# A change to a kernel

A Trainium2 kernel in raw Bass. Each change is traced through the code before it is run; then its result is given, and at the end why.

## The inputs

From the reference program:

~~~python
D_MODEL = 1024
BATCH = 1
SEQ = 256
DEPTH = 2
MEM_LEN = 256
HEAD_DIM = 128
A_HEADS = 8
B_HEADS = 8
A_WIDTH = A_HEADS * HEAD_DIM
B_WIDTH = B_HEADS * HEAD_DIM
EVEN_WIDTH = A_WIDTH + B_WIDTH
EVEN_IN = 3 * A_WIDTH + 3 * B_WIDTH + EVEN_WIDTH
C_WIDTH = D_MODEL
C_BLOCKS = 8
C_BLOCK_DIM = C_WIDTH // C_BLOCKS
CONV_WIDTH = 4
RG_C = 8.0
D_HEADS = 8
D_WIDTH = D_HEADS * HEAD_DIM
ODD_WIDTH = C_WIDTH + D_WIDTH
ODD_IN = C_WIDTH + 3 * D_WIDTH + ODD_WIDTH
HGRN_CHUNK = 32
RET_CHUNK = 64
MOBA_BLOCK = 256
MOBA_TOPK = 3
MOBA_QCHUNK = 16
ROPE_THETA = 500000.0
ROPE_DIM = HEAD_DIM // 4
RET_THETA = 10000.0
XA_HEADS = 4
XA_HEAD_DIM = 128
XA_WIDTH = XA_HEADS * XA_HEAD_DIM
N_EVEN = (DEPTH + 1) // 2
N_ODD = DEPTH // 2
EPS = 1e-6
kernel_name = 'hybrid_hgrn2_moba_rglru_retention'
~~~

The reference program's inputs, by name, type and shape:

~~~text
x: float32 [1, 256, 1024]
mem: float32 [1, 256, 1024]
positions: int32 [1, 256]
hgrn_lb_logits: float32 [3, 1024]
ev_norm: float32 [1, 1024]
ev_w_in: float32 [1, 1024, 8192]
ev_hgrn_gain: float32 [1, 1024]
ev_w_out: float32 [1, 2048, 1024]
od_norm: float32 [1, 1024]
od_w_in: float32 [1, 1024, 6144]
od_conv_w: float32 [1, 4, 1024]
od_conv_b: float32 [1, 1024]
od_rg_wa: float32 [1, 8, 128, 128]
od_rg_ba: float32 [1, 1024]
od_rg_wx: float32 [1, 8, 128, 128]
od_rg_bx: float32 [1, 1024]
od_rg_lambda: float32 [1, 1024]
od_ret_gain: float32 [1, 1024]
od_ret_bias: float32 [1, 1024]
od_w_out: float32 [1, 2048, 1024]
xa_norm: float32 [2, 1024]
xa_mem_norm: float32 [2, 1024]
xa_wq: float32 [2, 1024, 512]
xa_wkv: float32 [2, 1024, 1024]
xa_wo: float32 [2, 512, 1024]
final_norm: float32 [1024]
~~~

## The kernel

This version passes the check below. Parts that the changes do not touch are left out, as marked.

~~~python
from contextlib import ExitStack
import numpy as np
import concourse.bass as bass
from concourse import mybir
F32 = mybir.dt.float32
F32R = mybir.dt.float32r
I32 = mybir.dt.int32
ALU = mybir.AluOpType
ACT = mybir.ActivationFunctionType
AX_X = mybir.AxisListType.X
P = 128
S = 256
D = 1024
KC = D // P
T = S // P
# ... lines 16 to 28 left out
PARAM_ROWS = [("ev_norm", 8), ("hgrn_lb_logits", 24), ("ev_hgrn_gain", 8), ("od_norm", 8), ("od_conv_w", 32),
              ("od_conv_b", 8), ("od_rg_ba", 8), ("od_rg_bx", 8), ("od_rg_lambda", 8), ("od_ret_gain", 8),
              ("od_ret_bias", 8), ("xa_norm", 16), ("xa_mem_norm", 16)]
PARAM_AT, N_ROWS = {}, 0
for _name, _rows in PARAM_ROWS:
    PARAM_AT[_name] = N_ROWS
    N_ROWS += _rows
C_INV_RET, C_INV_MOBA, C_SIGN_RET, C_SIGN_MOBA, C_LOG_G, N_CONST = 0, 1, 2, 3, 4, 12
SLABS = []
for _g in range(2):
    SLABS += [("A", "f", "F", _g), ("A", "q", "F", _g), ("A", "i", "T", _g), ("A", "z", "F", _g)]
for _g in range(2):
    SLABS += [("B", "q", "F", _g), ("B", "k", "F", _g), ("B", "v", "T", _g), ("B", "z", "F", _g)]
SLABS += [("OUT0", (0, 0), "T", 0), ("OUT0", (0, 1), "T", 0), ("OUT0", (1, 0), "T", 0), ("OUT0", (1, 1), "T", 0)]
SLABS += [("XA0", "k", "F", 0), ("XA0", "q", "F", 0), ("XA0", "v", "T", 0), ("XA0", "o", "W", 0), ("XA1", "k", "F", 0)]
for _g in range(2):
    SLABS += [("C", "x", "F", _g), ("C", "z", "F", _g)]
for _g in range(2):
    SLABS += [("D", "q", "F", _g), ("D", "k", "F", _g), ("D", "v", "T", _g), ("D", "z", "F", _g)]
SLABS += [("OUT1", (0, 0), "T", 0), ("OUT1", (0, 1), "T", 0), ("OUT1", (1, 0), "T", 0), ("OUT1", (1, 1), "T", 0)]
SLABS += [("XA1", "v", "T", 0), ("XA1", "q", "F", 0), ("XA1", "o", "W", 0)]
NSLAB = len(SLABS)
def slab(stage, part, g=0):
    return [n for n, s in enumerate(SLABS) if s[0] == stage and s[1] == part and s[3] == g][0]
# ... lines 53 to 60 left out
def hybrid_trunk(nc, I, out):
    with ExitStack() as ctx:
        def sb(name, shape, dt=F32):
            return ctx.enter_context(nc.sbuf_tensor(name, shape, dt))
        def sem(name):
            return ctx.enter_context(nc.semaphore(name))
# ... lines 67 to 69 left out
        xT_hi = sb("xT_hi", [P, KC, S], F32R)
        xT_lo = sb("xT_lo", [P, KC, S], F32R)
        y_hi = sb("y_hi", [P, 2 * KC, S], F32R)
        y_lo = sb("y_lo", [P, 2 * KC, S], F32R)
        x_sb = sb("x_residual", [P, T, D])
        memT = sb("memT", [P, KC, S])
        W = sb("work", [P, 6, 1024])
        v_sb = sb("v_rows", [P, T, 512])
        zs = sb("z_silu", [P, 4, S])
        att = sb("att", [P, 4, S])
        kend_rows = sb("kend_rows", [P, T, 4, P])
        states = sb("states", [P, 4, NCH - 1, P])
        prm_rows = sb("prm_rows", [P, 2, P])
# ... lines 83 to 91 left out
        dist = sb("dist", [P, 3 * P])
        dmask = sb("dmask", [P, 4, 3 * P])
        trig = sb("trig", [P, 4, S])
# ... lines 95 to 100 stand in the diff
        rg_w = states_row[:, 0:2048].rearrange("p (m h c) -> p m h c", m=4, h=4)
# ... lines 102 to 108 stand in the diff
        w_landed = [sem(f"w_landed{i}") for i in range(2)]
        hi_ready = sem("hi_ready")
        lo_ready = sem("lo_ready")
# ... lines 112 to 118 stand in the diff
        pos_landed = sem("pos_landed")
        rg_landed = [sem(f"rg_landed{g}") for g in range(2)]
        fgain_landed = sem("fgain_landed")
# ... lines 122 to 133 left out
        sumsq = sem("sumsq")
# ... lines 135 to 137 left out
        turned = sem("turned")
# ... lines 139 to 186 left out
        root_ready = sem("root_ready")
        h_ready = sem("h_ready")
# ... lines 189 to 197 stand in the diff
            c = PARAM_AT[name] + k
            return prm[:, c:c + 1]
        def dram_slab(n):
            stage, part, kind, g = SLABS[n]
            if stage in ("A", "B"):
                col = {"A": "qfi", "B": "qkv"}[stage].find(part) * D + 3 * D * (stage == "B")
                if part == "z":
                    col = 6 * D + D * (stage == "B")
                return I["ev_w_in"][0][:, col + 512 * g:col + 512 * g + 512].rearrange("(k p) n -> p k n", p=P)
            if stage in ("C", "D"):
                col = {"x": 0, "q": D, "k": 2 * D, "v": 3 * D, "z": 4 * D + D * (stage == "D")}[part]
                return I["od_w_in"][0][:, col + 512 * g:col + 512 * g + 512].rearrange("(k p) n -> p k n", p=P)
            if stage in ("OUT0", "OUT1"):
                w = I["ev_w_out" if stage == "OUT0" else "od_w_out"][0]
                kh, c = part
                return w[D * kh:D * kh + D, 512 * c:512 * c + 512].rearrange("(k p) n -> p k n", p=P)
            layer = int(stage[2])
            if part == "q":
                return I["xa_wq"][layer].rearrange("(k p) n -> p k n", p=P)
            if part in "kv":
                c = 512 * (part == "v")
                return I["xa_wkv"][layer][:, c:c + 512].rearrange("(k p) n -> p k n", p=P)
            return I["xa_wo"][layer].rearrange("(k p) n -> p k n", p=P)
        def raw_quarter(n, q):
            kind = SLABS[n][2]
            r = raw[:, n % 2, :]
            if kind == "F":
                return r.rearrange("p (k c) -> p k c", k=KC)[:, :, P * q:P * q + P]
            if kind == "T":
                return r.rearrange("p (k c) -> p k c", k=KC)[:, 2 * q:2 * q + 2, :]
            return r.rearrange("p (k c) -> p k c", k=4)[:, 2 * (q % 2):2 * (q % 2) + 2,
                                                        512 * (q // 2):512 * (q // 2) + 512]
        def ring_quarter(ring, n, q):
            return ring[:, q, :].rearrange("p (k c) -> p k c", k=KC if SLABS[n][2] == "F" else 2)
# ... lines 232 to 235 left out
        def filled(eng, n, u, half=0):
            kind = SLABS[n][2]
            eng.wait_ge(quarter_used, 4 * n + (2 * u + 2 if kind == "F" else 2 * half + 2 if kind == "W" else 4))
# ... lines 239 to 243 left out
        @block.sync
        def _(sp):
# ... lines 246 to 251 stand in the diff
                if n >= 2:
                    sp.wait_ge(lo_ready, 4 * (n - 1))
                if n == slab("B", "z", 0):
                    sp.dma_start(mem_rows, I["mem"][0].rearrange("(t p) d -> p t d", p=P)).then_inc(mem_landed, 16)
                if n == slab("C", "x", 0):
                    for m, name in enumerate(("od_rg_wa", "od_rg_wx")):
                        for g in range(2):
                            sp.dma_start(rg_w[:, 2 * g + m], I[name][0][4 * g:4 * g + 4].rearrange(
# ... lines 260 to 271 stand in the diff
        @block.gpsimd
        def _(pool):
# ... lines 274 to 312 left out
            def chunk_ends(g):
                pool.wait_ge(b_ready, g + 1)
                bc = wview(2).rearrange("p (c s) -> p c s", s=HGRN_CHUNK)
                pool.tensor_tensor(wview(5).rearrange("p (c s) -> p c s", s=HGRN_CHUNK),
# ... lines 317 to 320 left out
                pool.tensor_tensor(wview(1), wview(1), wview(5), ALU.mult).then_inc(kend_ready, 1)
# ... lines 322 to 335 left out
            rg_products(1)
            for i in range(5, 8):
# ... lines 338 to 351 stand in the diff
                    return
                if q == 0:
                    act.wait_ge(w_landed[n % 2], 16 * (n // 2 + 1))
                if n >= 1:
                    act.wait_ge(quarter_used, 4 * (n - 1) + q + 1)
                act.activation(ring_quarter(w_hi, n, q), raw_quarter(n, q), ACT.Copy).then_inc(hi_ready, 1)
            def square_half(i, src, c):
                if i and c == 0:
                    act.wait_ge(inv_ready, i)
                for t in range(T):
                    act.drain()
                    last = act.activation(junk[:, 0:512], src[:, t, 512 * c:512 * c + 512], ACT.Square,
# ... lines 364 to 370 stand in the diff
                for k in range(KC):
                    if k % 2 == 0:
                        act.wait_ge(turned, j0 + k // 2 + 1)
                    act.activation(xT_hi[:, k, :], head[k // 2][:, S * (k % 2):S * (k % 2) + S], ACT.Copy,
                                   scale=param(gain, gk + k)).then_inc(xT_hi_ready, 1)
            def mn_high(layer):
                for k in range(KC):
                    act.activation(y_hi[:, k, :], memT[:, k, :], ACT.Copy,
                                   scale=param("xa_mem_norm", KC * layer + k)).then_inc(mn_hi_ready, 1)
# ... lines 380 to 389 left out
            def copy_bank(n, u, dst, s):
                filled(act, n, u)
                act.activation(dst, bank(n, u)[:], ACT.Copy).then_inc(s, 1)
                act.drain().then_inc(free_of(n, u), 1)
            def v_rows(n):
                for t in range(T):
                    copy_bank(n, t, v_sb[:, t, :], v_ready)
            def y_high(i):
                G = i % 4
                act.wait_ge(y_ready, i + 1)
                act.activation(y_hi[:, 4 * G:4 * G + 4, :], y_src(i), ACT.Copy).then_inc(y_hi_ready, 1)
# ... lines 401 to 415 stand in the diff
            act.activation(soft[:, 2, :], soft[:, 1, :], ACT.Exp, scale=-1.0).then_inc(soft_exp, 1)
            def squares_a(g):
                for u in range(2):
                    act.wait_ge(o_psum, 2 * g + u + 1)
                    act.activation(W[:, 5, 512 * u:512 * u + 512], head[u][:], ACT.Square).then_inc(o_square, 1)
            def rstd_a(g):
                for u in range(2):
                    act.wait_ge(ms_psum, 2 * g + u + 1)
                    act.activation(W[:, 5, 512 * u:512 * u + 512], head[2 + u][:], ACT.Ln, bias=st[:, 60:61])
                act.drain()
                act.activation(wview(5), wview(5), ACT.Exp, scale=-0.5).then_inc(o_rstd, 1)
            def stage_a(g):
                f, q, i, z = (slab("A", c, g) for c in "fqiz")
                ahead(f, 0)
                if g:
                    silu(slab("A", "z", 0))
# ... lines 432 to 452 left out
                act.activation(wview(0), wview(0), ACT.Ln).then_inc(lnf_ready, 1)
# ... lines 454 to 458 left out
                act.activation(wview(3), wview(2), ACT.Exp).then_inc(exps_ready, 1)
                act.activation(wview(0), wview(2), ACT.Exp, scale=-1.0).then_inc(exps_ready, 1)
                ahead(i, 1)
                act.wait_ge(bend_ready, g + 1)
                act.activation(wview(5), wview(5), ACT.Exp).then_inc(eend_ready, 1)
# ... lines 464 to 467 left out
                for u in range(2):
                    act.wait_ge(kend_turned, 2 * g + u + 1)
                    act.activation(kend_rows[:, u, :, :].rearrange("p h d -> p (h d)"), head[2 + u][:], ACT.Copy
# ... lines 471 to 474 left out
            def softmax_exp(i, h, moba):
                act.wait_ge(row_max, i)
                for t in range(T):
                    if moba:
                        pr = wview(2, 2)[:, 384 * h + 128 * t:384 * h + 128 + 256 * t]
                    else:
                        pr = wview(2, 2)[:, 512 * h + 256 * t:512 * h + 256 * t + 256]
                    c = 2 * h + t
                    src = pr if moba else head[h][:, 256 * t:256 * t + 256]
                    act.activation(pr, src, ACT.Exp, bias=st[:, 24 + c:25 + c], scale=SCALE,
                                   accum_out=st[:, 32 + c:33 + c]).then_inc(probs, 1)
            def stage_b(g):
                q, k, v, z = (slab("B", c, g) for c in "qkvz")
                ahead(q, 0)
                silu(slab("A", "z", 1) if g == 0 else slab("B", "z", 0))
# ... lines 490 to 503 left out
                else:
                    act.wait_ge(mem_landed, 16)
                    square_half(1, mem_rows, 0)
                    square_half(1, mem_rows, 1)
# ... lines 508 to 513 stand in the diff
                    y_high(1)
                ahead(v, 0)
                copy_bank(k, 1, W[:, 1, 512:1024], k_rows)
                ahead(v, 1)
                ahead(v, 2)
                if g:
                    for j in range(4):
                        act.wait_ge(turned, 4 + j + 1)
                        act.activation(memT[:, 2 * j:2 * j + 2, :], head[j][:].rearrange("p (k t) -> p k t", k=2),
                                       ACT.Copy).then_inc(memT_ready, 1)
# ... lines 524 to 533 left out
            def turned_probs(i, h, cols):
                act.wait_ge(probs_turned, i)
                act.activation(wview(4, 2)[:, cols * h:cols * h + cols], head[h][:, 0:cols], ACT.Copy
                               ).then_inc(probsT_ready, 1)
            def cross(layer):
                X = f"XA{layer}"
                nk, nq, nv, no = (slab(X, c) for c in "kqvo")
# ... lines 541 to 552 left out
                xT_high(1 + 2 * layer, 8 + 8 * layer, "xa_norm", KC * layer)
                ahead(nq, 0)
# ... lines 555 to 558 left out
                act.preload_act_table(ACT.Exp)
                def query(h):
                    act.wait_ge(quarter_used, 4 * nq + h + 1)
                    act.activation(blocks(0)[:, h, :], bank(nq, h % 2, h // 2)[:, 0:S], ACT.Copy).then_inc(q_rows, 1)
                    act.drain().then_inc(free_of(nq, h % 2, h // 2), 1)
                for h in range(4):
                    if h < 3:
                        ahead(nq, h + 1)
                    query(h)
# ... lines 568 to 574 stand in the diff
                softmax_exp(base + 8, 3, False)
                if layer == 0:
                    ahead(nxt, 2)
                    turned_probs(8 + 1, 0, 512)
                    turned_probs(8 + 2, 1, 512)
                    ahead(nxt, 3)
                    v_rows(nv)
                    turned_probs(8 + 3, 2, 512)
                    turned_probs(8 + 4, 3, 512)
# ... lines 584 to 594 stand in the diff
            def out_stage(name, layer, i):
                n = slab(name, (0, 0))
                ahead(n, 0)
                silu(slab("B" if layer == 0 else "D", "z", 1))
# ... lines 599 to 614 left out
                mn_high(layer)
# ... lines 616 to 620 left out
                square_half(i, x_sb, 0)
                ahead(n + 3, 2)
                ahead(n + 3, 3)
            def wo_stage(no, i, ahead_too):
# ... lines 625 to 630 stand in the diff
            stage_a(0)
            stage_a(1)
            stage_b(0)
            for h in range(4):
                turned_probs(h + 1, h, 384)
            stage_b(1)
            out_stage("OUT0", 0, 2)
# ... lines 638 to 645 stand in the diff
            ahead(n, 2)
            copy_bank(n, 0, kx[:, 0:2, :].rearrange("p h t -> p (h t)"), k_rows)
            ahead(n, 3)
            xT_high(2, 12, "od_norm", 0)
            def silu_of_c(g):
                silu(slab("C", "z", g))
# ... lines 652 to 659 left out
            def decays(g):
                act.preload_act_table(ACT.Exp)
                act.drain()
                act.wait_ge(soft_ready, 1)
                for h in range(4):
                    act.activation(blocks(5)[:, h, :], blocks(3)[:, h, :], ACT.Exp,
                                   scale=soft[:, 7, 4 * g + h:4 * g + h + 1])
            def tanhs(g):
                act.drain()
                for h in range(4):
                    last = act.activation(blocks(3)[:, h, :], blocks(3)[:, h, :], ACT.Tanh,
                                          scale=soft[:, 6, 4 * g + h:4 * g + h + 1])
                last.then_inc(decay_ready, 1)
            def root_c(g):
                act.wait_ge(one_minus, g + 1)
                act.activation(wview(3), wview(3), ACT.Sqrt).then_inc(root_ready, 1)
            def stage_c(g):
                cx, z = slab("C", "x", g), slab("C", "z", g)
                cxp = wview(0, 2)[:, 0:4 * (S + 3)].rearrange("p (h t) -> p h t", h=4)
                def rows(u):
                    filled(act, cx, u)
                    if g:
                        act.wait_ge(xf_ready, 2 * g)
                    act.activation(cxp[:, 2 * u:2 * u + 2, 3:S + 3], bank(cx, u)[:].rearrange("p (h t) -> p h t", h=2),
                                   ACT.Copy).then_inc(cx_ready, 1)
                    act.drain().then_inc(free_of(cx, u), 1)
                ahead(cx, 0)
# ... lines 687 to 689 left out
                else:
                    n = slab("XA1", "k")
                    copy_bank(n, 1, kx[:, 2:4, :].rearrange("p h t -> p (h t)"), k_rows)
                ahead(cx, 1)
                if g:
# ... lines 695 to 708 stand in the diff
                ahead(z, 3)
                gate(g, 0)
            def rstd_d(g):
                for u in range(2):
                    act.wait_ge(ms_psum, 4 + 2 * g + u + 1)
                    act.activation(W[:, 4, 512 * u:512 * u + 512], head[u][:], ACT.Ln, bias=st[:, 60:61])
                act.drain()
                act.activation(wview(4), wview(4), ACT.Exp, scale=-0.5).then_inc(o_rstd, 1)
            def dm(g, h):
# ... lines 718 to 720 left out
                act.activation(dmask[:, h, :], dist[:], ACT.Exp, scale=const[:, C_LOG_G + i:C_LOG_G + i + 1],
                               bias=st[:, 61:62]).then_inc(dmask_ready, 1)
            def stage_d(g):
                q, k, v, z = (slab("D", c, g) for c in "qkvz")
# ... lines 725 to 733 left out
                else:
                    silu(slab("D", "z", 0))
# ... lines 736 to 763 left out
                for u in range(2):
                    act.wait_ge(o_psum, 10 + 2 * g + u + 1)
                    act.activation(W[:, 4, 512 * u:512 * u + 512], head[u][:], ACT.Copy).then_inc(o_copied, 1)
                ahead(z, 3)
                for u in range(2):
                    act.wait_ge(cen_psum, 2 * g + u + 1)
                    act.activation(W[:, 5, 512 * u:512 * u + 512], head[2 + u][:], ACT.Square).then_inc(o_square, 1)
                act.preload_act_table_set("natural_log_exp_and_others")
            stage_c(0)
            stage_c(1)
            stage_d(0)
# ... lines 775 to 786 stand in the diff
                n, q = divmod(4 * n + q + 3, 4)
                if n >= NSLAB:
                    return
                dve.wait_ge(hi_ready, 4 * n + q + 1)
                dve.tensor_tensor(ring_quarter(w_lo, n, q), raw_quarter(n, q),
                                  ring_quarter(w_hi, n, q).bitcast(F32), ALU.subtract).then_inc(lo_ready, 1)
            def rstd(i):
                dve.wait_ge(sumsq, 2 * (i + 1))
                dve.tensor_tensor(st[:, 4:6], st[:, 0:2], st[:, 2:4], ALU.add)
                dve.drain()
                dve.tensor_scalar(st[:, 4:6], st[:, 4:6], 1.0 / D, EPS, ALU.mult, ALU.add)
                dve.drain()
                dve.reciprocal(st[:, 4:6], st[:, 4:6]).then_inc(inv_ready, 1)
                dve.wait_ge(rstd_ready, i + 1)
            def norm_rows(i, src, dst):
                rstd(i)
                for c in range(2):
                    for t in range(T):
                        last = dve.tensor_scalar(dst[:, t, 512 * c:512 * c + 512], src[:, t, 512 * c:512 * c + 512],
                                                 st[:, 6 + t:7 + t], None, ALU.mult)
                    last.then_inc(normed, 1)
            def xT_low(i, gain, gk):
                for k in range(KC):
                    dve.wait_ge(xT_hi_ready, KC * i + k - k % 2 + 2)
# ... lines 811 to 813 left out
            def mn_low(layer, use, ks):
                for k in ks:
                    dve.wait_ge(mn_hi_ready, KC * use + k + 1)
                    dve.scalar_tensor_tensor(out=y_lo[:, k, :], in0=memT[:, k, :],
                                             scalar=param("xa_mem_norm", KC * layer + k),
                                             in1=y_hi[:, k, :].bitcast(F32),
                                             op0=ALU.mult, op1=ALU.subtract).then_inc(mn_lo_ready, 1)
            def add_turn(n, c, half=0):
                for t in range(T):
                    filled(dve, n, t, half)
                    dve.tensor_tensor(x_sb[:, t, 512 * c:512 * c + 512], bank(n, t, half)[:],
                                      x_sb[:, t, 512 * c:512 * c + 512], ALU.add).then_inc(x_added, 1)
                dve.drain().then_inc(free_of(n, 0, half), 1)
# ... lines 827 to 837 stand in the diff
            dve.drain()
            dve.tensor_tensor(lbp[:, 3, :], lbp[:, 3, :], lg[:, 2, :], ALU.max)
# ... lines 840 to 843 left out
            lam = prm[:, PARAM_AT["od_rg_lambda"]:PARAM_AT["od_rg_lambda"] + KC]
# ... lines 845 to 857 left out
            def angles():
                pos = W[:, 3, S:2 * S]
                ang = trig
                kk = wview(4).rearrange("p (a t) -> p a t", a=4)[:, 0:2, :]
# ... lines 862 to 936 left out
            def stage_a(g):
                f, q, i, z = (slab("A", c, g) for c in "fqiz")
# ... lines 939 to 950 left out
                dve.tensor_scalar(wview(1), wview(0), -1.0, 1.0, ALU.mult, ALU.add).then_inc(f_ready, 1)
# ... lines 952 to 961 left out
                dve.tensor_tensor_scan(wview(2), scan_mask[:], wview(0), 0.0, ALU.mult, ALU.add).then_inc(b_ready, 1)
# ... lines 963 to 965 left out
                dve.tensor_tensor(wview(0), wview(1), wview(0), ALU.mult).then_inc(kinv_ready, 1)
# ... lines 967 to 977 left out
                for h in range(4):
                    dve.wait_ge(att_psum, 2 * g + h // 2 + 1)
                    for t in range(T):
# ... lines 981 to 1006 left out
            def softmax_max(i, h, moba):
                dve.wait_ge(scores, i)
                if moba:
                    for t in range(T):
                        c = 2 * h + t
                        a, b = 128 * t, 128 + 256 * t
                        sc = wview(2, 2)[:, 384 * h + a:384 * h + b]
                        dve.tensor_tensor_reduce(out=sc, in0=head[h][:, a:b], in1=causal[:, a:b], scale=1.0,
                                                 scalar=3 * NEG, op0=ALU.add, op1=ALU.max,
                                                 accum_out=st[:, 16 + c:17 + c])
                else:
                    dve.tensor_reduce(st[:, 16 + 2 * h:18 + 2 * h], head[h][:].rearrange("p (t k) -> p t k", t=2),
                                      AX_X, ALU.max)
                dve.drain()
                dve.tensor_scalar(st[:, 24 + 2 * h:26 + 2 * h], st[:, 16 + 2 * h:18 + 2 * h], -SCALE, None, ALU.mult
                                  ).then_inc(row_max, 2)
            def softmax_norm(i, h, moba):
                dve.wait_ge(probs, i)
                dve.reciprocal(st[:, 40 + 2 * h:42 + 2 * h], st[:, 32 + 2 * h:34 + 2 * h])
                dve.drain()
                for t in range(T):
                    c = 40 + 2 * h + t
                    pr = (wview(2, 2)[:, 384 * h + 128 * t:384 * h + 128 + 256 * t] if moba else
                          wview(2, 2)[:, 512 * h + 256 * t:512 * h + 256 * t + 256])
                    last = dve.tensor_scalar(pr, pr, st[:, c:c + 1], None, ALU.mult)
# ... lines 1032 to 1039 left out
            def stage_b(g):
                q, k, v, z = (slab("B", c, g) for c in "qkvz")
# ... lines 1042 to 1047 left out
                if g:
                    gated_b(0)
                ahead(k, 0)
# ... lines 1051 to 1060 stand in the diff
                rope_moba(1, k_rows, k_ready, 2 * g + 2)
                ahead(v, 2)
                ahead(v, 3)
                ahead(z, 0)
# ... lines 1065 to 1078 left out
            def cross(layer):
                X = f"XA{layer}"
                nk, nq, nv, no = (slab(X, c) for c in "kqvo")
# ... lines 1082 to 1085 left out
                norm_rows(2 + 2 * layer, x_sb, W[:, 0:2, :])
                for q in range(1, 4):
                    ahead(first, q)
                xT_low(1 + 2 * layer, "xa_norm", KC * layer)
                ahead(nq, 0)
                ahead(nq, 1)
                ahead(nq, 2)
                softmax_max(8 + 4 * layer + 1, 0, False)
# ... lines 1094 to 1100 stand in the diff
                if layer == 0:
                    ahead(nq + 1, 1)
                softmax_norm(base + 6, 2, False)
                softmax_norm(base + 8, 3, False)
# ... lines 1105 to 1110 stand in the diff
                    dve.tensor_tensor(y_lo[:, KC + 2 * u:KC + 2 * u + 2, :],
                                      head[u][:].rearrange("p (h t) -> p h t", h=2),
                                      y_hi[:, KC + 2 * u:KC + 2 * u + 2, :].bitcast(F32), ALU.subtract
                                      ).then_inc(y_lo_ready, 1)
            def out_stage(name, layer, use):
                n = slab(name, (0, 0))
# ... lines 1117 to 1127 left out
                mn_low(layer, use, range(0, 4))
                ahead(n + 2, 1)
                mn_low(layer, use, range(4, 8))
# ... lines 1131 to 1140 left out
            stage_b(1)
            out_stage("OUT0", 0, 0)
            cross(0)
# ... lines 1144 to 1152 stand in the diff
            for q in range(1, 4):
                ahead(n, q)
            xT_low(2, "od_norm", 0)
            def conv(g, u):
                cxp = wview(0, 2)[:, 0:4 * (S + 3)].rearrange("p (h t) -> p h t", h=4)
                xf = y_src(4 + g)
                dve.wait_ge(cx_ready, 2 * g + u + 1)
                dve.drain()
                for h in (2 * u, 2 * u + 1):
                    dve.tensor_scalar(xf[:, h, :], cxp[:, h, 0:S], param("od_conv_w", 4 * g + h),
                                      param("od_conv_b", 4 * g + h), ALU.mult, ALU.add)
                for j in range(1, 4):
                    dve.drain()
                    for h in (2 * u, 2 * u + 1):
                        last = dve.scalar_tensor_tensor(out=xf[:, h, :], in0=cxp[:, h, j:j + S],
                                                        scalar=param("od_conv_w", KC * j + 4 * g + h),
                                                        in1=xf[:, h, :], op0=ALU.mult, op1=ALU.add)
                last.then_inc(xf_ready, 1)
# ... lines 1171 to 1175 left out
            def gated_c(g):
                row = wview(2) if g == 0 else v_sb[:, :, :].rearrange("p t c -> p (t c)")
                dve.wait_ge(root_ready, g + 1)
                dve.tensor_tensor(wview(4), wview(4), wview(3), ALU.mult)
                dve.drain()
                dve.tensor_tensor_scan(row, wview(5), wview(4), 0.0, ALU.mult, ALU.add)
# ... lines 1182 to 1184 left out
            def stage_c(g):
                cx, z = slab("C", "x", g), slab("C", "z", g)
                if g == 0:
                    cxp = wview(0, 2)[:, 0:4 * (S + 3)].rearrange("p (h t) -> p h t", h=4)
                    dve.memset(cxp[:, :, 0:3], 0.0)
                ahead(cx, 0)
                ahead(cx, 1)
# ... lines 1192 to 1202 stand in the diff
                ahead(z, 3)
            def rope_full(n, u, w, done):
                filled(dve, n, u)
                src = bank(n, u)[:].rearrange("p (h t) -> p h t", h=2)
# ... lines 1207 to 1209 left out
                for a, b in ((0, 64), (64, 0)):
                    dve.tensor_tensor(tmp[a:a + 64], src[b:b + 64], trig[b:b + 64, 1:2, :].broadcast_to([64, 2, S]),
                                      ALU.mult)
                dve.tensor_tensor(dst, src, trig[:, 0:1, :].broadcast_to([P, 2, S]), ALU.mult)
# ... lines 1214 to 1236 left out
            def stage_d(g):
                q, k, v, z = (slab("D", c, g) for c in "qkvz")
# ... lines 1239 to 1260 left out
                decayed(g, (0, 1))
                ahead(z, 0)
# ... lines 1263 to 1268 stand in the diff
            stage_d(1)
# ... lines 1270 to 1283 stand in the diff
                pe.wait_ge(hi_ready, 4 * n + q + 1)
                pe.wait_ge(lo_ready, 4 * n + q + 1)
# ... lines 1286 to 1289 left out
            def quarter_f(n, q, x_hi=xT_hi, x_lo=xT_lo, norm=None, four_banks=False):
# ... lines 1291 to 1300 left out
                for k in range(KC):
                    if norm is not None:
                        pe.wait_ge(xT_lo_ready, KC * norm + k + 1)
                    pe.matmul(dst, wh[:, k, :], x_hi[:, k, :], start=(k == 0), stop=False)
                    pe.matmul(dst, wh[:, k, :], x_lo[:, k, :], start=False, stop=False)
                    last = pe.matmul(dst, wl[:, k, :], x_hi[:, k, :], start=False, stop=(k == KC - 1))
                last.then_inc(quarter_used, 1)
            def quarter_t(n, q, x_hi, x_lo, k0, half=0, start=True, stop=True):
                first = start and (q % 2 == 0 if SLABS[n][2] == "W" else q == 0)
                final = stop and (q % 2 == 1 if SLABS[n][2] == "W" else q == 3)
                if first:
                    for t in range(T):
# ... lines 1313 to 1315 left out
                for t in range(T):
                    dst = bank(n, t, half)[:]
                    tok = slice(P * t, P * t + P)
# ... lines 1319 to 1322 left out
                last.then_inc(quarter_used, 1)
            def slab_f(n, qs=range(4), x=(xT_hi, xT_lo), norm=None):
                for q in qs:
                    quarter_f(n, q, x[0], x[1], norm=norm if q == 0 else None)
# ... lines 1327 to 1329 left out
            def turn_rows(src, norm):
                for k in range(KC):
                    if k % 4 == 0:
                        pe.wait_ge(normed, 2 * norm + k // 4 + 1)
                    for t in range(T):
                        last = pe.transpose(head[k // 2][:, S * (k % 2) + P * t:S * (k % 2) + P * t + P],
                                            src[:, t, P * k:P * k + P], ident[:])
# ... lines 1337 to 1347 stand in the diff
                    for c in range(NCH - 1):
                        t, j = divmod(c, 4)
                        r = slice(HGRN_CHUNK * j, HGRN_CHUNK * j + HGRN_CHUNK)
# ... lines 1351 to 1353 left out
            def out_a(g):
                pe.wait_ge(state_ready, 4 * g + 4)
                for h in range(4):
                    dst = head[h // 2][:, S * (h % 2):S * (h % 2) + S]
                    for t in range(T):
# ... lines 1359 to 1371 left out
            def stage_a(g):
                f, q, i, z = (slab("A", c, g) for c in "fqiz")
                slab_f(f, [0, 1, 2], norm=0 if g == 0 else None)
                if g:
                    out_a(0)
                slab_f(f, [3])
                if g:
                    mean_square_a(0)
                slab_f(q)
# ... lines 1381 to 1385 left out
                for h in range(4):
                    for t in range(T):
# ... lines 1388 to 1393 left out
                for t in range(T):
# ... lines 1395 to 1398 left out
                slab_f(z, [0, 1])
# ... lines 1400 to 1403 left out
                slab_f(z, [2, 3])
                pe.wait_ge(state_ready, 4 * g + 2)
                own_states(g, 2)
            def values_out(h, spans):
                dst = head[h // 2][:, S * (h % 2):S * (h % 2) + S]
                for j, (t, a, w, src) in enumerate(spans):
                    last = pe.matmul(dst[:, a:a + w], v_sb[:, t, P * h:P * h + P], src, start=(j == 0),
                                     stop=(j == len(spans) - 1), skip_group_check=True)
                return last
            def turn_probs_b(g):
                for h in range(4):
                    pe.wait_ge(probs_norm, 4 * g + h + 1)
                    for c in range(3):
                        last = pe.transpose(head[h][:, P * c:P * c + P],
                                            wview(2, 2)[:, 384 * h + P * c:384 * h + P * c + P], ident[:])
                    last.then_inc(probs_turned, 1)
            def out_b(g):
                pe.wait_ge(v_ready, 4 + 2 * g + 2)
                pe.wait_ge(probsT_ready, 4 * g + 4)
                for h in range(4):
                    pt = wview(4, 2)[:, 384 * h:384 * h + 384]
# ... lines 1425 to 1427 left out
            def stage_b(g):
                q, k, v, z = (slab("B", c, g) for c in "qkvz")
                if g == 0:
                    slab_f(q, [0, 1, 2])
                    out_a(1)
                    slab_f(q, [3])
                    mean_square_a(1)
                    slab_f(k)
                    slab_t(v)
                else:
                    slab_f(q, [0])
                    turn_probs_b(0)
                    slab_f(q, [1, 2])
                    out_b(0)
                    slab_f(q, [3])
                    slab_f(k)
                    slab_t(v, [0])
                    pe.wait_ge(y_ready, 3)
                    turn_rows(mem_rows, 1)
# ... lines 1447 to 1456 left out
                slab_f(z)
            def out_proj(name, layer):
                n = slab(name, (0, 0))
# ... lines 1460 to 1472 left out
                slab_t(n + 2, x=(y_hi, y_lo), k0=KC, start=False)
                slab_t(n + 3, x=(y_hi, y_lo), k0=KC, start=False)
            def cross(layer):
                X = f"XA{layer}"
                nk, nq, nv, no = (slab(X, c) for c in "kqvo")
                pe.wait_ge(mn_lo_ready, KC * (2 * layer + 1))
                if layer == 0:
                    slab_f(nk, x=(y_hi, y_lo))
# ... lines 1481 to 1483 left out
                turn_rows(W[:, 0:2, :], 2 + 2 * layer)
                def score(h):
# ... lines 1486 to 1488 left out
                    for t in range(T):
# ... lines 1490 to 1492 left out
                def turn_probs(h):
                    pe.wait_ge(probs_norm, 8 + 4 * layer + h + 1)
                    for t in range(T):
                        for kt in range(T):
                            last = pe.transpose(head[h][:, S * kt + P * t:S * kt + P * t + P],
                                                wview(2, 2)[:, 512 * h + S * t + P * kt:512 * h + S * t + P * kt + P],
                                                ident[:])
                    last.then_inc(probs_turned, 1)
                for q in range(4):
                    quarter_f(nq, q, norm=i if q == 0 else None, four_banks=True)
# ... lines 1503 to 1516 left out
                for h in range(4):
                    pe.wait_ge(probsT_ready, 8 + 4 * layer + max(h + 1, 2))
                    pt = wview(4, 2)[:, 512 * h:512 * h + 512]
# ... lines 1520 to 1522 left out
                for q in range(4):
                    if q < 2:
                        pe.wait_ge(y_lo_ready, (5 if layer == 0 else 11) + q)
                    quarter_t(no, q, y_hi, y_lo, KC + 2 * (q % 2), half=q // 2)
# ... lines 1527 to 1532 left out
            pe.wait_ge(mn_lo_ready, 2 * KC)
            slab_f(slab("XA1", "k"), x=(y_hi, y_lo))
            turn_rows(W[:, 0:2, :], 3)
# ... lines 1536 to 1542 left out
                                         y_src(4 + g)[:, h, :], start=True, stop=True)
                        if h % 2:
                            last.then_inc(gates_psum, 1)
# ... lines 1546 to 1556 stand in the diff
                    pe.matmul(head[u][:], avg[:], W[:, 5, 512 * u:512 * u + 512], start=True, stop=True
                              ).then_inc(ms_psum, 1)
            def stage_d(g):
                q, k, v, z = (slab("D", c, g) for c in "qkvz")
                slab_f(q, [0])
                if g:
                    mean_square_d(0)
                slab_f(q, [1, 2, 3])
                slab_f(k)
# ... lines 1566 to 1576 left out
                slab_f(z, [0, 1])
# ... lines 1578 to 1583 left out
                slab_f(z, [2])
# ... lines 1585 to 1588 left out
                slab_f(z, [3])
# ... lines 1590 to 1609 left out
def kernel(**inputs):
# ... lines 1611 to 1618 left out
    for name, a in given.items():
        arrays[f"in_{name}_dram"] = a
        aps[name] = nc.dram_tensor(f"in_{name}_dram", a.shape, _mybir.dt.from_np(a.dtype), kind="ExternalInput").ap()
# ... lines 1622 to 1625 left out
~~~

## The check

Each version is built for the chip and then run in the instruction-level simulator with its race detector on. The run must end, and the outputs must be finite and agree with the reference within bounds. A version can fail by a data race, a semaphore race, a deadlock, NaN or inf, wrong values, a read of memory that it has not written, or a refusal by the build. The simulator fills memory that was never written with NaN and refuses most reads of bytes that still belong to an earlier tile.

## Change 1, to the kernel above

~~~diff
--- before.py
+++ after.py
@@ -95,6 +95,8 @@
         lbp = sb("lbp", [P, 6, KC])
         soft = sb("soft", [P, 8, KC])
         st = sb("stats", [P, 64])
+        def wview(i, n=1):
+            return W[:, i:i + n, :].rearrange("p a b -> p (a b)")
         states_row = states[:, :, :, :].rearrange("p a b c -> p (a b c)")
         kend_row = kend_rows[:, :, :, :].rearrange("p a b c -> p (a b c)")
         mem_rows = states_row[:, 0:2048].rearrange("p (t d) -> p t d", t=T)
@@ -102,7 +104,7 @@
         am = states_row[:, 0:1536].rearrange("p (h c) -> p h c", h=4)
         junk = kend_row
         rope_tmp = kend_row.rearrange("p (h t) -> p h t", h=4)
-        fgain = kend_row
+        fgain = wview(1)
         kx = scan_mask[:, :].rearrange("p (h t) -> p h t", h=4)
         proj = [ctx.enter_context(nc.psum_tensor(f"proj{i}", [P, 512], F32)) for i in range(4)]
         head = [ctx.enter_context(nc.psum_tensor(f"head{i}", [P, 512], F32)) for i in range(4)]
@@ -112,7 +114,6 @@
         quarter_used = sem("quarter_used")
         bank_free = [sem(f"bank_free{i}") for i in range(4)]
         x_landed = [sem(f"x_landed{t}") for t in range(T)]
-        junk_done = sem("junk_done")
         a_squared = sem("a_squared")
         mem_landed = sem("mem_landed")
         prm_landed = sem("prm_landed")
@@ -189,9 +190,9 @@
         dmask_ready = sem("dmask_ready")
         o_copied = sem("o_copied")
         cen_psum = sem("cen_psum")
+        gained = sem("gained")
         fin_ready = sem("fin_ready")
-        def wview(i, n=1):
-            return W[:, i:i + n, :].rearrange("p a b -> p (a b)")
+        fin_act = sem("fin_act")
         def blocks(i):
             return W[:, i, :].rearrange("p (h t) -> p h t", h=4)
         def param(name, k):
@@ -246,6 +247,15 @@
             for t in range(T):
                 sp.dma_start(x_sb[:, t, :], I["x"][0][P * t:P * t + P, :]).then_inc(x_landed[t], 16)
             for n in range(NSLAB):
+                if n == 1:
+                    for name, rows in PARAM_ROWS:
+                        src = I[name]
+                        src = (src.rearrange("(k p) -> k p", p=P) if len(src.shape) == 1 else
+                               src.rearrange("a (k p) -> (a k) p", p=P) if len(src.shape) == 2 else
+                               src.rearrange("a b (k p) -> (a b k) p", p=P))
+                        r = PARAM_AT[name]
+                        t = r // P
+                        sp.dma_start(prm_rows[r - P * t:r - P * t + rows, t, :], src).then_inc(prm_landed, 16)
                 if n == 2:
                     sp.dma_start(const[:], I["shape_constants"]).then_inc(pos_landed, 16)
                     sp.dma_start(W[:, 3, 0:S].bitcast(I32), I["positions"].broadcast_to([P, S])).then_inc(pos_landed, 16)
@@ -260,12 +270,12 @@
                                 "h i j -> i h j")).then_inc(rg_landed[g], 16)
                 sp.dma_start(raw[:, n % 2, :].rearrange("p (k c) -> p k c", k=4 if SLABS[n][2] == "W" else KC),
                              dram_slab(n)).then_inc(w_landed[n % 2], 16)
-            sp.wait_ge(junk_done, 1)
+            sp.wait_ge(turned, 4 * 5)
             sp.dma_start(fgain, I["final_norm"].rearrange("(a d) -> a d", a=1).broadcast_to([P, D])
                          ).then_inc(fgain_landed, 16)
             for c in range(2):
                 for t in range(T):
-                    sp.wait_ge(fin_ready, 2 * c + t + 1)
+                    sp.wait_ge(fin_act if t else fin_ready, c + 1)
                     sp.dma_start(out[0][P * t:P * t + P, 512 * c:512 * c + 512], x_sb[:, t, 512 * c:512 * c + 512]
                                  ).then_inc(out_landed, 16)
             sp.wait_ge(out_landed, 16 * 4)
@@ -338,14 +348,6 @@
                 y_low(i)
         @block.scalar
         def _(act):
-            for name, rows in PARAM_ROWS:
-                src = I[name]
-                src = (src.rearrange("(k p) -> k p", p=P) if len(src.shape) == 1 else
-                       src.rearrange("a (k p) -> (a k) p", p=P) if len(src.shape) == 2 else
-                       src.rearrange("a b (k p) -> (a b k) p", p=P))
-                r = PARAM_AT[name]
-                t = r // P
-                act.dma_start(prm_rows[r - P * t:r - P * t + rows, t, :], src).then_inc(prm_landed, 16)
             def ahead(n, q):
                 n, q = divmod(4 * n + q + 3, 4)
                 if n >= NSLAB:
@@ -364,7 +366,6 @@
                                           accum_out=st[:, 2 * c + t:2 * c + t + 1])
                 last.then_inc(sumsq, 1)
             def root(i):
-                act.preload_act_table(ACT.Sqrt)
                 act.wait_ge(inv_ready, i + 1)
                 act.activation(st[:, 6:8], st[:, 4:6], ACT.Sqrt).then_inc(rstd_ready, 1)
             def xT_high(i, j0, gain, gk):
@@ -401,15 +402,16 @@
             act.preload_act_table(ACT.Sqrt)
             for t in range(T):
                 act.wait_ge(x_landed[t], 16)
-            square_half(0, x_sb, 0)
-            square_half(0, x_sb, 1)
+                act.drain()
+                act.activation(junk[:], x_sb[:, t, :], ACT.Square, accum_out=st[:, t:t + 1]).then_inc(sumsq, 1)
             root(0)
+            ahead(-1, 1)
             act.wait_ge(prm_turned, 1)
             act.activation(prm[:], proj[0][:, 0:N_ROWS], ACT.Copy).then_inc(prm_ready, 1)
             act.drain()
             xT_high(0, 0, "ev_norm", 0)
-            for q in range(3):
-                ahead(-1, 1 + q)
+            ahead(-1, 2)
+            ahead(-1, 3)
             act.wait_ge(lb_max, 1)
             act.activation(lbp[:, 0:3, :], lbp[:, 0:3, :], ACT.Exp).then_inc(lb_exp, 1)
             act.wait_ge(soft_abs, 1)
@@ -508,6 +510,7 @@
                 ahead(k, 2)
                 copy_bank(k, 0, W[:, 1, 0:512], k_rows)
                 if g:
+                    act.preload_act_table(ACT.Sqrt)
                     root(1)
                 ahead(k, 3)
                 if g == 0:
@@ -568,7 +571,8 @@
                     if h >= 2:
                         softmax_exp(base + 2 * h - 2, h - 2, False)
                 nxt = nq + 1
-                ahead(nxt, 0)
+                if layer == 0:
+                    ahead(nxt, 0)
                 softmax_exp(base + 6, 2, False)
                 if layer == 0:
                     ahead(nxt, 1)
@@ -584,11 +588,13 @@
                 else:
                     for h in range(4):
                         turned_probs(12 + h + 1, h, 512)
+                    ahead(nxt, 0)
                 for u in range(2):
                     act.wait_ge(o_psum, 8 + 2 * layer + (4 if layer else 0) + u + 1)
                     act.activation(y_hi[:, KC + 2 * u:KC + 2 * u + 2, :], head[u][:].rearrange("p (h t) -> p h t", h=2),
                                    ACT.Copy).then_inc(y_hi_ready, 1)
             def norm_high(i):
+                act.preload_act_table(ACT.Sqrt)
                 act.wait_ge(x_added, 4 * (i - 1))
                 square_half(i, x_sb, 1)
                 root(i)
@@ -625,6 +631,8 @@
                 for q in range(4):
                     if ahead_too:
                         ahead(no, q)
+                    if ahead_too and q == 1:
+                        mn_high(1)
                     if q == 3:
                         act.wait_ge(x_added, 4 * (i - 1) - 2)
                         square_half(i, x_sb, 0)
@@ -638,8 +646,6 @@
             cross(0)
             wo_stage(slab("XA0", "o"), 3, True)
             n = slab("XA1", "k")
-            act.wait_ge(quarter_used, 4 * (slab("XA0", "v") + 1))
-            mn_high(1)
             ahead(n, 0)
             norm_high(3)
             ahead(n, 1)
@@ -695,14 +701,14 @@
                     decays(0)
                 ahead(cx, 2)
                 rows(0)
+                ahead(cx, 3)
+                rows(1)
                 if g:
                     tanhs(0)
-                ahead(cx, 3)
                 ahead(z, 0)
-                rows(1)
+                ahead(z, 1)
                 if g:
                     root_c(0)
-                ahead(z, 1)
                 ahead(z, 2)
                 if g:
                     y_high(4)
@@ -775,12 +781,17 @@
             stage_d(1)
             out_stage("OUT1", 1, 4)
             cross(1)
+            act.preload_act_table(ACT.Sqrt)
             act.wait_ge(x_added, 14)
             square_half(5, x_sb, 0)
             act.wait_ge(x_added, 16)
             square_half(5, x_sb, 1)
-            act.drain().then_inc(junk_done, 1)
             root(5)
+            act.wait_ge(gained, 2)
+            act.drain()
+            for c in range(2):
+                act.activation(x_sb[:, 1, 512 * c:512 * c + 512], W[:, 3, 512 * c:512 * c + 512], ACT.Copy,
+                               scale=st[:, 7:8]).then_inc(fin_act, 1)
         @block.vector
         def _(dve):
             def ahead(n, q):
@@ -827,11 +838,14 @@
                 dve.nop().then_inc(free_of(n, 1, half), 1)
             dve.memset(st[:, 60:61], EPS)
             dve.memset(st[:, 61:62], float(np.log(SCALE)))
+            dve.memset(st[:, 2:4], 0.0)
+            dve.drain()
             norm_rows(0, x_sb, W[:, 0:2, :])
+            ahead(-1, 1)
             dve.wait_ge(prm_ready, 1)
             xT_low(0, "ev_norm", 0)
-            for q in range(3):
-                ahead(-1, 1 + q)
+            ahead(-1, 2)
+            ahead(-1, 3)
             lg = prm[:, PARAM_AT["hgrn_lb_logits"]:PARAM_AT["hgrn_lb_logits"] + 3 * KC].rearrange(
                 "p (j k) -> p j k", j=3)
             dve.tensor_tensor(lbp[:, 3, :], lg[:, 0, :], lg[:, 1, :], ALU.max)
@@ -1051,10 +1065,10 @@
                 ahead(k, 1)
                 if g == 0:
                     gated_a(1)
+                ahead(k, 2)
+                if g:
+                    norm_rows(1, mem_rows, mem_rows)
                 rope_moba(0, q_rows, q_ready, 2 * g + 2)
-                ahead(k, 2)
-                if g:
-                    norm_rows(1, mem_rows, mem_rows)
                 ahead(k, 3)
                 ahead(v, 0)
                 ahead(v, 1)
@@ -1094,7 +1108,8 @@
                 ahead(nq, 3)
                 softmax_max(8 + 4 * layer + 2, 1, False)
                 softmax_norm(base + 2, 0, False)
-                ahead(nq + 1, 0)
+                if layer == 0:
+                    ahead(nq + 1, 0)
                 softmax_max(8 + 4 * layer + 3, 2, False)
                 softmax_norm(base + 4, 1, False)
                 softmax_max(8 + 4 * layer + 4, 3, False)
@@ -1105,6 +1120,8 @@
                 if layer == 0:
                     ahead(nq + 1, 2)
                     ahead(nq + 1, 3)
+                else:
+                    ahead(nq + 1, 0)
                 for u in range(2):
                     i = (4 if layer == 0 else 10) + u + 1
                     dve.wait_ge(y_hi_ready, i)
@@ -1144,9 +1161,10 @@
             no, n = slab("XA0", "o"), slab("XA1", "k")
             for q in range(4):
                 ahead(no, q)
+                if q == 1:
+                    mn_low(1, 1, range(KC))
                 if q == 2:
                     add_turn(no, 0, 0)
-            mn_low(1, 1, range(KC))
             add_turn(no, 1, 1)
             ahead(n, 0)
             norm_rows(3, x_sb, W[:, 0:2, :])
@@ -1192,11 +1210,11 @@
                 ahead(cx, 2)
                 conv(g, 0)
                 ahead(cx, 3)
+                ahead(z, 0)
+                conv(g, 1)
+                ahead(z, 1)
                 if g:
                     one_minus_a2(0)
-                ahead(z, 0)
-                ahead(z, 1)
-                conv(g, 1)
                 ahead(z, 2)
                 if g:
                     gated_c(0)
@@ -1263,6 +1281,12 @@
                 decayed(g, (2, 3))
                 for j in range(1, 4):
                     ahead(z, j)
+            def times_gain(c):
+                for t in (1, 0):
+                    last = dve.tensor_tensor(W[:, 2 + t, 512 * c:512 * c + 512], x_sb[:, t, 512 * c:512 * c + 512],
+                                             fgain[:, 512 * c:512 * c + 512], ALU.mult)
+                    if t:
+                        last.then_inc(gained, 1)
             stage_c(0)
             stage_c(1)
             stage_d(0)
@@ -1270,14 +1294,14 @@
             out_stage("OUT1", 1, 2)
             cross(1)
             add_turn(slab("XA1", "o"), 0, 0)
+            dve.wait_ge(fgain_landed, 16)
+            times_gain(0)
             add_turn(slab("XA1", "o"), 1, 1)
+            times_gain(1)
             rstd(5)
-            dve.wait_ge(fgain_landed, 16)
             for c in range(2):
-                for t in range(T):
-                    part = slice(512 * c, 512 * c + 512)
-                    dve.scalar_tensor_tensor(out=x_sb[:, t, part], in0=x_sb[:, t, part], scalar=st[:, 6 + t:7 + t],
-                                             in1=fgain[:, part], op0=ALU.mult, op1=ALU.mult).then_inc(fin_ready, 1)
+                part = slice(512 * c, 512 * c + 512)
+                dve.tensor_scalar(x_sb[:, 0, part], W[:, 2, part], st[:, 6:7], None, ALU.mult).then_inc(fin_ready, 1)
         @block.tensor
         def _(pe):
             def split_ready(n, q):
@@ -1337,11 +1361,11 @@
                     if k % 2:
                         last.then_inc(turned, 1)
             pe.wait_ge(masks_ready, 1)
-            turn_rows(W[:, 0:2, :], 0)
             pe.wait_ge(prm_landed, 16 * len(PARAM_ROWS))
             pe.transpose(proj[0][:, 0:P], prm_rows[:, 0, :], ident[:])
             pe.transpose(proj[0][:, P:N_ROWS], prm_rows[0:N_ROWS - P, 1, :], ident[0:N_ROWS - P, 0:N_ROWS - P]
                          ).then_inc(prm_turned, 1)
+            turn_rows(W[:, 0:2, :], 0)
             pe.wait_ge(prm_ready, 1)
             def own_states(g, h0):
                 for h in (h0, h0 + 1):
@@ -1546,11 +1570,10 @@
             def stage_c(g):
                 cx, z = slab("C", "x", g), slab("C", "z", g)
                 slab_f(cx, norm=2 if g == 0 else None)
-                slab_f(z, [0, 1, 2])
+                slab_f(z)
                 if g:
                     pe.wait_ge(igate_ready, g)
                 gates(g)
-                slab_f(z, [3])
             def mean_square_d(g):
                 for u in range(2):
                     pe.wait_ge(o_square, 4 + 2 * g + u + 1)
~~~

### Trace

1. Hunks in order.
 - `wview` moves up. `fgain` becomes `wview(1)`, that is W[:,1,:], instead of `kend_row`.
 - `junk_done` goes; `gained` and `fin_act` arrive.
 - SP: the 13 parameter DMAs move from ACT to n == 1. The `fgain` DMA now waits `turned` 20. The stores wait `fin_act` or `fin_ready`.
 - ACT: `root` loses its preload and its callers gain one. The first squares are full rows into `junk[:]`. `ahead(-1, 1)` moves earlier.
 - ACT: `ahead(nxt, 0)` is deferred for layer 1; `mn_high(1)` moves into `wo_stage`; stage_c is reordered; a new tail scales x_sb[:,1].
 - DVE: memset of st[:,2:4]; `norm_rows(1)` before `rope_moba(0)`; `ahead`, `mn_low` and stage_c reordered; `times_gain`.
 - PE: the prm transposes precede `turn_rows(0)`; z quarter 3 precedes `gates`.

2. Names and sizes. `W` is created above `wview`, so `fgain = wview(1)` resolves, and it holds 1024 columns = D. `junk[:]` is 2·4·128 = 1024 columns, matching `x_sb[:, t, :]`. Both printed uses of `junk_done`, the increment and the wait, are removed together. No buffer grows.

3. Parameter DMAs. SP reaches n == 1 with no wait, because `lo_ready` is awaited only for n >= 2. The row total is 160: rows 0..127 in t = 0 and 32 rows in t = 1, so od_norm through xa_mem_norm stay inside their halves (128 falls exactly at xa_norm). PE waits `16 * len(PARAM_ROWS)`, the full total of all 13, so no partial count is trusted. This respects the Trainium skill's page on DMA, which says only the full count means landed.

4. Start-up sums. ACT drains, then squares row t with `accum_out=st[:, t:t+1]` and increments `sumsq`: 1, then 2. DVE `rstd(0)` waits 2 and adds st[:,0:2] to st[:,2:4]. Are columns 2:4 written? `dve.memset(st[:, 2:4], 0.0)` followed by `dve.drain()` does that on the same engine. ACT next writes columns 0:4 in `square_half(1, ...)` behind `inv_ready` 1, which DVE raises after its add. The two `junk` writes are separated by the drain in the loop.

5. Start-up deadlock? ACT: `root(0)` needs `inv_ready` 1, which comes from DVE after `sumsq` 2. Then `ahead(-1, 1)` gives divmod(0, 4) = slab 0, quarter 0, needing `w_landed[0]` 16 from SP's n = 0 DMA. Then it waits `prm_turned`.
 PE now does those transposes right after `masks_ready` and `prm_landed`, depending on nothing from ACT. `turn_rows(0)` then needs `normed`, which DVE raised in `norm_rows` before its own `ahead(-1, 1)`. DVE's `hi_ready` 1 is already issued by ACT before its `prm_turned` wait. ACT reads proj[0] while PE writes head banks, so the banks differ. PE waits `prm_ready` before any slab reuses proj[0]. No cycle.

6. Sqrt tables. `root` is called at 0 (Sqrt preloaded at the top), 1 (new preload), inside `norm_high` (new preload), and 5 (new preload). Only Square, in its function family as filler or in the set, stands between these preloads and `root`. The Trainium skill's page on ScalarE says the compiler places loads anyway. The start of `cross` on ACT is left out; the printed definition of `norm_high` carries its own preload.

7. stage_b, g = 1. Can `norm_rows(1)` before the rope hang? DVE needs `sumsq` 4 and `rstd_ready` 2. ACT's printed path to `root(1)` is the two squares of mem_rows, then `ahead(k, 2)`, which waits `quarter_used` 4k+2, `copy_bank(k, 0)`, then root. PE reaches k quarter 1 with low halves DVE made earlier. None of the printed ACT lines waits on `q_ready`; lines 490 to 503 are left out. ACT's squares write `junk`, which is `kend_row`. The rope now follows `sumsq` 4.

8. `mn_high(1)` lost its wait `quarter_used >= 4 * (v + 1)`. What still protects y_hi[:,0:8]? In `wo_stage`, `ahead(no, 0)` handles index 4·no + 3, slab `no`, quarter 3, and waits `4 * (no - 1) + 3 + 1` = 4·no. In SLABS XA0 "o" follows "v", so 4·no = 4·(v+1): the same value. At q == 1 this has passed. DVE's y_lo writes wait `mn_hi_ready` 8+k+1, hence also follow it. XA0 "o" reads blocks KC and up, disjoint bytes. Closed by `act.wait_ge(quarter_used, 4 * (n - 1) + q + 1)`.
 Progress: ACT's `ahead(no, 1)` needs `quarter_used` 4·no+1, for which DVE's y_lo and low halves are already issued. DVE's `mn_low` waits only on ACT.

9. cross(1). `ahead(o, 0)` is the last quarter, o quarter 3. ACT now does it after the four `turned_probs`, which need `probs_norm`; DVE raises that in `softmax_norm` before its own deferred `ahead`. PE's output matmuls wait for `v_ready` and `probsT_ready`, which ACT raises before this quarter, so ACT's `o_psum` copies proceed. Order of quarters matches on both engines. Closed.

10. stage_c, order per engine. ACT: cx2, rows(0), cx3, rows(1), tanhs(0), z0, z1, root_c(0), z2. DVE: cx2, conv 0, cx3, z0, conv 1, z1, one_minus(0), z2, gated_c(0). PE: cx, z, gates.
 With g = 1, rows(1) waits `quarter_used` 4cx+4 and `xf_ready` 2. The first needs cx quarter 3, split since `ahead(cx, 0)`; the second came from stage_c(0). DVE z0 waits ACT z0, after tanhs, which waits for nothing from DVE. ACT z1 loads the next slab: SP needs `lo_ready` 4z, covering cx, which DVE finished earlier. `root_c` waits `one_minus` 1; DVE reaches it after z1, which ACT issued before `root_c`. PE's z quarter 3 needs only z0. No cycle.

11. Same stage, data. decays, tanhs, one_minus, root and gated keep their relative order on W3 to W5. conv 1 writes `y_src(5)`; its definition and the body of `one_minus_a2` are left out. rows(1) writes cxp, W0 and 12 columns of W1. Nothing printed makes these overlap.

12. The `fgain` DMA into W1. `turn_rows` runs for norms 0..4, each giving 4 increments, so `turned` 20 is the last transposition of W[:,0:2] in cross(1). Later printed uses are `blocks(0)` (W0), `wview(2,2)` (W2, W3) and `wview(4,2)` (W4, W5). W1 has no other printed user. SP's loop is finished by then or ends without needing the tail.

13. Tail. `add_turn` ends in `dve.drain()`, then `times_gain(0)` reads x_sb and `fgain` after `fgain_landed` and writes W2 and W3. Were the probabilities there still being read? PE's `turn_probs` precedes the "o" quarters whose `quarter_used` `filled` awaits. The drains in `rstd(5)` follow `times_gain(1)`, so W2 is visible to the last `tensor_scalar`, and `rstd_ready` 6 makes st[:,6:7] and ACT's square reads complete before x_sb[:,0] is overwritten.
 ACT waits `gained` 2, raised on the two t = 1 products, so its read of W3 and overwrite of x_sb[:,1] follow DVE's reads. Its `act.drain()` makes st[:,7:8] visible. SP takes `fin_ready` 1, 2 for t = 0 and `fin_act` 1, 2 for t = 1, each raised by one engine.

14. Weighing. No printed line yields a fault. The riskiest new access is the DMA into W1 while cross(1) still runs; `sp.wait_ge(turned, 4 * 5)` closes it on the printed users. The next is the overwrite of x_sb[:,1], closed by `gained`. Left-out lines around the W1 users and ACT's stage_b keep some doubt. The forecast is that the version passes.

Verdict before the run: it passes the check (chance of passing: 86 in 100).

### Result

The version passed the check.

## Why change 1 passed

A near version failed with a data race:

~~~text
RaceCondition: Single-core race (core 0)
READ(stats) without proper synchronization with prior op WRITE(stats) which is DVE instruction #3, but this READ is only synchronized with DVE instructions through #0.
Prior Instruction I-1242 : DVE Memset out=[dt.float32@stats_set+2:[[64, 128], [1, 2]]] mode=Const constant=0 
Current Instruction I-1244 : DVE TensorTensor wait:S[sumsq]>=2 out=[dt.float32@stats_set+4:[[64, 128], [1, 2]]] in=[dt.float32@stats_set:[[64, 128], [1, 2]], dt.float32@stats_set+2:[[64, 128], [1, 2]]] op=AluOpType.add 
~~~

From that version to this one:

~~~diff
--- before.py
+++ after.py
@@ -840,4 +840,5 @@
             dve.memset(st[:, 61:62], float(np.log(SCALE)))
             dve.memset(st[:, 2:4], 0.0)
+            dve.drain()
             norm_rows(0, x_sb, W[:, 0:2, :])
             ahead(-1, 1)
@@ -1066,8 +1067,8 @@
                     gated_a(1)
                 ahead(k, 2)
+                if g:
+                    norm_rows(1, mem_rows, mem_rows)
                 rope_moba(0, q_rows, q_ready, 2 * g + 2)
                 ahead(k, 3)
-                if g:
-                    norm_rows(1, mem_rows, mem_rows)
                 ahead(v, 0)
                 ahead(v, 1)
~~~

The new start-up squares whole rows, so only st[:,0:2] receive sums from ACT. DVE still adds `st[:, 0:2]` and `st[:, 2:4]` in `rstd(0)`, and the change supplies the second pair itself with `dve.memset(st[:, 2:4], 0.0)`. That makes a write and a read of the same bytes on one engine. `dve.wait_ge(sumsq, 2)` does not order them, because `sumsq` is raised by ACT, which has waited for nothing of DVE's by then. The line that does is `dve.drain()` after the memset.

The near version lacked that drain. Its message names the pair: I-1242, the Memset of stats_set+2, and I-1244, the TensorTensor with `S[sumsq]>=2` that reads stats_set+2, synchronized with DVE only "through #0" while the write is "#3". The rule comes from the message and from the Trainium skill's page on VectorE, which says a same-engine read after write is not made safe by the pipeline flush that follows each op.

The near version also ran `norm_rows(1, mem_rows, mem_rows)` after the rope and `ahead(k, 3)`. Its run stopped at the start-up race, so the message says nothing about that move.

On a chip. No chip run of this version is shown, and a pass in the simulator leaves that open.

The trace in hindsight. The forecast was right. Step 4 decided it: it asked who writes columns 2:4 and closed on the memset and `dve.drain()`, the very pair that the near version's message names. Step 12 is worded too broadly in one place: "W1 has no other printed user" holds only for the printed lines that follow `turned` 20. `wview(1)` is used in stage A, `W[:, 1, 0:512]` in stage B, and the 12-column tail of `cxp` in stage C; all precede the load of `fgain`, so its conclusion stands. Steps 7, 11 and 12 rested partly on left-out lines; the pass settles those doubts for the simulator. The later place of `norm_rows(1)` was not reached by that run. By the printed lines it would have been a deadlock: DVE's `ahead(k, 3)` waits for the `hi_ready` of ACT's `ahead(k, 3)`, which stands after `root(1)`, and `root(1)` waits for the `inv_ready` that `norm_rows(1)` raises.

To carry over. When a change makes a Vector instruction write what a later Vector instruction reads, look between them for a drain, or a wait that follows from the writer's completion; a wait on another engine's semaphore, here `sumsq`, does not order the pair when that engine has not itself waited for the writer.
